# A change to a kernel

A Trainium2 kernel in raw Bass. Each change is traced through the code before it is run; then its result is given, and at the end why.

## The inputs

From the reference program:

~~~python
D_MODEL = 1024
BATCH = 1
SEQ = 512
DEPTH = 2
N_EVEN = (DEPTH + 1) // 2
N_ODD = DEPTH // 2
DN_ALPHA = (2 * DEPTH) ** 0.25
DN_BETA = (8 * DEPTH) ** -0.25
LN_EPS = 1e-5
RWKV_WIDTH = D_MODEL // 2
RWKV_HEAD_DIM = 64
RWKV_HEADS = RWKV_WIDTH // RWKV_HEAD_DIM
W_LORA = 64
A_LORA = 64
G_LORA = 128
RWKV_GN_EPS = 64e-5
RWKV_COLS = 3 * RWKV_WIDTH + W_LORA + A_LORA + G_LORA
RWKV_SPLITS = [RWKV_WIDTH, 2 * RWKV_WIDTH, 3 * RWKV_WIDTH, 3 * RWKV_WIDTH + W_LORA, 3 * RWKV_WIDTH + W_LORA + A_LORA]
LRU_WIDTH = D_MODEL // 2
LRU_BLOCKS = 8
LRU_BLOCK = LRU_WIDTH // LRU_BLOCKS
LRU_C = 8.0
LRU_CONV = 4
EVEN_IN = RWKV_COLS + 2 * LRU_WIDTH
EVEN_MIX = RWKV_WIDTH + LRU_WIDTH
CONF_WIDTH = D_MODEL // 2
CONF_CONV = 31
SSM_INNER = D_MODEL
SSM_HEAD_DIM = 64
SSM_HEADS = SSM_INNER // SSM_HEAD_DIM
SSM_GROUPS = 2
SSM_HEADS_PER_GROUP = SSM_HEADS // SSM_GROUPS
SSM_STATE = 128
SSM_CONV = 4
SSM_CHUNK = 128
SSM_XBC = SSM_INNER + 2 * SSM_GROUPS * SSM_STATE
N_MEM = 256
~~~

The reference program's inputs, by name, type and shape:

~~~text
x: float32 [1, 512, 1024]
mem: float32 [1, 256, 1024]
ev_w_in: float32 [1, 1024, 2816]
ev_mu: float32 [1, 1792]
ev_w0: float32 [1, 512]
ev_w2: float32 [1, 64, 512]
ev_a0: float32 [1, 512]
ev_a2: float32 [1, 64, 512]
ev_g2: float32 [1, 128, 512]
ev_k_k: float32 [1, 512]
ev_k_a: float32 [1, 512]
ev_r_k: float32 [1, 8, 64]
ev_gn_g: float32 [1, 512]
ev_gn_b: float32 [1, 512]
ev_lru_conv_w: float32 [1, 4, 512]
ev_lru_conv_b: float32 [1, 512]
ev_lru_wa: float32 [1, 8, 64, 64]
ev_lru_ba: float32 [1, 512]
ev_lru_wx: float32 [1, 8, 64, 64]
ev_lru_bx: float32 [1, 512]
ev_lru_lam: float32 [1, 512]
ev_w_out: float32 [1, 1024, 1024]
od_w_in: float32 [1, 1024, 3600]
od_cf_conv_w: float32 [1, 31, 512]
od_cf_conv_b: float32 [1, 512]
od_cf_ln_g: float32 [1, 512]
od_cf_ln_b: float32 [1, 512]
od_ssm_conv_w: float32 [1, 4, 1536]
od_ssm_conv_b: float32 [1, 1536]
od_dt_bias: float32 [1, 16]
od_a_log: float32 [1, 16]
od_d_skip: float32 [1, 16]
od_ssm_norm_g: float32 [1, 1024]
od_w_out: float32 [1, 1536, 1024]
xa_wq: float32 [2, 1024, 1024]
xa_wk: float32 [2, 1024, 1024]
xa_wv: float32 [2, 1024, 1024]
xa_wo: float32 [2, 1024, 1024]
ffn_w1: float32 [2, 1024, 4096]
ffn_w2: float32 [2, 4096, 1024]
ln_mix_g: float32 [2, 1024]
ln_mix_b: float32 [2, 1024]
ln_mem_g: float32 [2, 1024]
ln_mem_b: float32 [2, 1024]
ln_ffn_g: float32 [2, 1024]
ln_ffn_b: float32 [2, 1024]
~~~

## The kernel

This version passes the check below. Parts that the changes do not touch are left out, as marked.

~~~python
from collections import deque
from contextlib import ExitStack
import concourse.bass as bass
from concourse import mybir
F32 = mybir.dt.float32
F32R = mybir.dt.float32r
ALU = mybir.AluOpType
ACT = mybir.ActivationFunctionType
AX_X = mybir.AxisListType.X
P = 128
T = 512
D = 1024
# ... lines 13 to 16 left out
CHUNK = 1024
# ... lines 18 to 25 left out
QUARTERS = 4
RC = 64
# ... lines 28 to 46 left out
for _l in range(2):
# ... lines 48 to 50 left out
    for _q in range(QUARTERS):
        STREAM += [(f"up{_l}_{_q}", 8), (f"down{_l}_{_q}", 14)]
FIRST = {}
_n = 0
for _name, _count in STREAM:
    FIRST[_name] = _n
    _n += _count
N_CHUNKS = _n
PRODUCTS = [("a11", "b11", "x", None), ("s3", "t3", "y", None), ("s2", "t2", "x", 0), ("a12", "b21", "z", None),
            ("s1", "t1", "x", 2), ("a22", "t4", "y", 1), ("s4", "b22", "x", 4)]
ADDED_TO = [(0, 0), (1, 1), (1, 0), (0, 0), (1, 1), (1, 0), (0, 1)]
BANK_PAIR = {"z": 0, "y": 2, "x": 4}
B_BLOCK = {"b11": 0, "b21": 2, "b12": 4, "b22": 6}
FREED_BY = {"b21": 6, "b12": 8, "b11": 10, "b22": 12}
EXTRA_SLOTS = 2
T_ORDER = ("t3", "t2", "t1", "t4")
# ... lines 67 to 72 left out
for _name, _count in STREAM:
    _down = _name.startswith("down")
# ... lines 75 to 89 left out
NTH_PLAIN = {_c: _n for _n, _c in enumerate(PLAIN)}
DOWN_OF = {FIRST[f"down{_l}_{_q}"] + _i: (QUARTERS * _l + _q, _i) for _l in range(2) for _q in range(QUARTERS) for _i in range(14)}
# ... lines 92 to 107 left out
for _l in range(2):
# ... lines 109 to 135 left out
    for _q in range(QUARTERS):
        TILES += [(f"up{_l}_0", 2), (f"lnt{_l}_1", 1), (f"up{_l}_0", 6)] if _q == 0 else [(f"up{_l}_{_q}", 8)]
        TILES += [(f"down{_l}_{_q}", 6)]
# ... lines 139 to 166 left out
for _name, _count in TILES:
# ... lines 168 to 170 left out
    _seen[_kind] = _seen.get(_kind, 0) + (14 if _kind == "down" else _count)
# ... lines 172 to 177 left out
for _l in range(2):
    for _q in range(QUARTERS):
        for _n, _i in enumerate((7, 8, 11, 12, 13, 14)):
            RELEASED[f"down{_l}_{_q}", _n + 1] = _i
# ... lines 182 to 187 left out
def build(nc, x_tok, x_feat, mem_feat, weights, vectors, lora, lru_w, ln_rows, out):
    with ExitStack() as ctx:
# ... lines 190 to 261 left out
        XT_ = [pair(h_at, 2), pair(h_at, 3)]
# ... lines 263 to 265 left out
        def both(rows, first, second, *inner):
            one = mix[rows, (first - h_at) // 4:(first - h_at) // 4 + 1]
            return bass.AP(one.tensor, one.offset, [one.ap[0], ((second - first) // 4, 2), *inner])
# ... lines 269 to 285 left out
        t2 = sb("t2", [P, 2, CHUNK], at=stage_at)
        t3 = sb("t3", [P, 2, CHUNK], at=lora_at)
# ... lines 288 to 296 left out
        T_OPERAND = {"t1": b_raw[:, 4:6], "t2": t2[:], "t3": t3[:], "t4": b_raw[:, 0:2]}
        def b_block(name, m):
            return b_raw[:, B_BLOCK[name] + m]
# ... lines 300 to 303 left out
        def raw_chunk(c):
# ... lines 305 to 308 left out
            return b_block(name, i % 2) if name in B_BLOCK else T_OPERAND[name][:, i % 2]
# ... lines 310 to 361 left out
        def done_of(r, c):
            return small[:, r + 16 * c:r + 16 * c + 16]
        GROWTH, CROOT, RROOT = 0, 202, 206
        assert place["at"] <= nc.sbuf_usable_end and after_p1 + 20992 <= mix_end
        ps = [ctx.enter_context(nc.psum_tensor(f"bank{i}", [P, 512], F32)) for i in range(8)]
        sems = {}
        def S(name):
            if name not in sems:
                sems[name] = ctx.enter_context(nc.semaphore(name))
            return sems[name]
        def V(name, i):
            c = VEC[name] + i
            return vec[:, c:c + 1]
        def bank(stg, i):
            return ps[BANK[stg, i]]
        def of(stg, suffix, n):
            return S(FAMILY[stg] + suffix), BEFORE[stg] + n
        def made(kind, n):
            return S("mixer_mm"), MADE[kind][n - 1]
        def out_sem(stg, n):
            return of(stg, "_out", RELEASED.get((stg, n), n))
        landed = [S(f"w_landed{i}") for i in range(W_SLOTS)]
        part_in = [S(f"part_in{i}") for i in range(4)]
        def block_in(name, d):
            return part_in[B_BLOCK[name] // 2], 16 * (d + 2)
        def operand_ready(suffix, n):
            return S("x_" + suffix), 4 + n
        block = ctx.enter_context(nc.Block())
        def bc(ap, n):
            return ap.unsqueeze(2).to_broadcast([ap.shape[0], ap.shape[1], n])
        def mid(ap, n):
            return ap.unsqueeze(1).to_broadcast([ap.shape[0], n, ap.shape[1]])
        @block.sync
        def _(sp):
            sp.dma_start(stage[:, 0:2], x_feat[:, 0:2]).then_inc(part_in[0], 16)
            sp.dma_start(w_raw[:, 0], weights[0]).then_inc(landed[0], 16)
            for i in range(1, 4):
                sp.dma_start(stage[:, 2 * i:2 * i + 2], x_feat[:, 2 * i:2 * i + 2]).then_inc(part_in[i], 16)
            sp.dma_start(w_raw[:, 1], weights[1]).then_inc(landed[1], 16)
            sp.dma_start(vec[:], vectors).then_inc(S("vec_in"), 16)
            sp.dma_start(lora_sb[:], lora).then_inc(S("const_in"), 16)
            sp.dma_start(lru_sb[:], lru_w).then_inc(S("const_in"), 16)
            ln_at = {FIRST["out0"] + 6: 0, FIRST["up0_0"] + 2: 1, FIRST["up0_3"] + 4: 2,
                     FIRST["out1"] + 9: 3, FIRST["up1_0"] + 2: 4, FIRST["up1_3"] + 4: 5}
            blocks_at = {FIRST[f"up{l}_{q}"] + 2: QUARTERS * l + q for l in range(2) for q in range(QUARTERS)}
            for c in PLAIN[2:]:
                if RAW_PREV[c] is not None:
                    sp.wait_ge(S("w_split"), RAW_PREV[c] + 1)
                sp.dma_start(w_raw[:, RAW[c]], weights[SOURCE[c]]).then_inc(landed[RAW[c]], 16)
                if c in blocks_at:
                    d = blocks_at[c]
                    l, q = divmod(d, QUARTERS)
                    if q == 0:
                        sp.wait_ge(S("pv_mm"), 8 * (l + 1))
                    for name in FREED_BY:
                        if q:
                            sp.wait_ge(S("w_split"), FIRST[f"down{l}_{q - 1}"] + FREED_BY[name] + 2)
                        n = B_BLOCK[name]
                        two = weights[DOWN_SOURCE[d] + n:DOWN_SOURCE[d] + n + 2].rearrange("c p w -> p c w")
                        sp.dma_start(b_raw[:, n:n + 2], two).then_inc(part_in[n // 2], 16)
                if c == FIRST["out0"] + 5:
                    sp.wait_ge(S("ro_mm"), 2)
                    sp.dma_start(h[:], x_tok).then_inc(S("h_moved"), 16)
                if c in ln_at:
                    n = ln_at[c]
                    if n == 0:
                        sp.wait_ge(S("mix_done"), 1)
                    if n:
                        sp.wait_ge(S("h_ready"), NT * n)
                    sp.dma_start(gb[:], ln_rows[n:n + 1].to_broadcast([P, 2, D])).then_inc(S("gb_in"), 16)
                if c == FIRST["in1"] + 8:
                    sp.wait_ge(S("h_ready"), NT * 3)
                    sp.dma_start(spill, h[:]).then_inc(S("h_moved"), 16)
                if c == FIRST["out1"] + 2:
                    sp.wait_ge(S("h_moved"), 32)
                    sp.wait_ge(*made("sy", 8))
                    sp.dma_start(h[:], spill).then_inc(S("h_moved"), 16)
            for t in range(NT - 1):
                sp.wait_ge(S("rows_shifted"), t + 1)
                sp.dma_start(out[:, t], h[:, t]).then_inc(S("stored"), 16)
            for half in range(2):
                part = slice(half * HALF, half * HALF + HALF)
                sp.wait_ge(S("out_rows"), half + 1)
                sp.dma_start(out[:, NT - 1, part], h[:, NT - 1, part]).then_inc(S("stored"), 16)
            sp.wait_ge(S("stored"), 16 * (NT + 1))
        @block.gpsimd
        def _(pool):
            def fill(t, value):
                pool.memset(t, value).then_inc(S("pool_step"), 1)
                fill.n += 1
                pool.wait_ge(S("pool_step"), fill.n)
            fill.n = 0
            def sel(t, op, base, pattern, mult, fillv, inner=None):
                pool.affine_select(out=t, in_=t, compare_op=op, fill=fillv, base=base, pattern=pattern,
                                   channel_multiplier=mult).then_inc(S("pool_step"), 1)
                fill.n += 1
                pool.wait_ge(S("pool_step"), fill.n)
            fill(ident[:], 0.0)
            sel(ident[:], ALU.not_equal, 0, [[-1, P]], 1, 1.0)
            fill(ones[:], 1.0)
            fill(bdones[:], 0.0)
            fill(bdones[0:64, 0:64], 1.0)
            fill(bdones[64:128, 64:128], 1.0)
            pool.tensor_scalar(center[:], bdones[:], -1.0 / RD, None, ALU.mult).then_inc(S("pool_step"), 1)
            fill.n += 1
            pool.wait_ge(S("pool_step"), fill.n)
            pool.tensor_tensor(center[:], center[:], ident[:], ALU.add).then_inc(S("pool_step"), 1)
            fill.n += 1
            pool.wait_ge(S("pool_step"), fill.n)
            fill(lastrow[:], 0.0)
            sel(lastrow[:], ALU.not_equal, -(P - 1), [[0, P]], 1, 1.0)
            fill(m_tri[:], 1.0)
            sel(m_tri[:], ALU.is_ge, 0, [[1, SC]], -1, 0.0)
            fill(eye2[:], 0.0)
# ... lines 476 to 487 left out
                sel(view, ALU.is_equal, 0, [[-2, RC // 2], [0, 2]], 1, 0.0)
                sel(view, ALU.is_ge, -1, [[0, RC // 2], [1, 2]], 0, 0.0)
            for v in range(1, 6):
                n = 1 << v
                for q in range(2):
                    rows = slice(RC * q, RC * q + RC)
                    view = m_lev[rows, v].rearrange("p (b u) -> p b u", u=2 * n)
                    sel(view, ALU.is_ge, -n, [[-2 * n, RC // (2 * n)], [0, 2 * n]], 1, 0.0)
                    sel(view, ALU.is_ge, 2 * n - 1, [[2 * n, RC // (2 * n)], [0, 2 * n]], -1, 0.0)
                    sel(view, ALU.is_ge, n - 1, [[0, RC // (2 * n)], [-1, 2 * n]], 0, 0.0)
            fill(m_scan[:], 1.0)
            fill(m_scan[:].rearrange("p (c t) -> p c t", t=RC)[:, :, 0:1], 0.0)
            fill(eps[:], LN_EPS)
            fill(small[:], 0.0)
            pool.memset(small[:, 250:251], GN_EPS).then_inc(S("masks"), 1)
            def differences(b):
                pool.wait_ge(S("r_cum"), b + 1)
                pool.tensor_tensor(s_dec[:], s_cum[:], s_dec[:], ALU.subtract).then_inc(S("r_diff"), 1)
                cum = s_cum[:].rearrange("p j (c t) -> p (j c) t", t=RC)
                pool.tensor_tensor(KH[b][:].rearrange("p j (c t) -> p (j c) t", t=RC),
                                   bc(dend[:, b].rearrange("p j c -> p (j c)"), RC), cum, ALU.subtract)\
                    .then_inc(S("r_diff"), 1)
            def r_times_k(b):
                pool.wait_ge(S("r_k"), b + 1)
                pool.tensor_tensor(BON[b][:], p0[:, 2 * b:2 * b + 2, PAD:PW], p0[:, 4 + 2 * b:6 + 2 * b, PAD:PW],
                                   ALU.mult).then_inc(S("r_rk"), 1)
            def clear(ap, n):
                pool.memset(ap, 0.0).then_inc(S("yt_zero"), 1)
            differences(0)
            r_times_k(0)
            differences(1)
            r_times_k(1)
            pool.wait_ge(S("chunk_done"), 22)
            clear(yt_(0, 1), 0)
            clear(yt_(1, 1), 0)
            pool.wait_ge(*made("rprod", 8))
            clear(yt_(0, 2), 0)
            pool.wait_ge(*made("rprod", 16))
            clear(yt_(1, 2), 0)
            for j in range(4):
                pool.wait_ge(S("lru_out"), 2 * j + 2)
                pool.tensor_tensor(lc[:, j], lc[:, j], li[:, j], ALU.mult).then_inc(S("l_gx"), 1)
                if j:
                    for b in range(2):
                        pool.wait_ge(*made("rz", 2 * j - 1 + b))
                        clear(yt_(b, j + 2), 0)
            for b in range(2):
                pool.wait_ge(*made("ryt", 9 + b))
                pool.tensor_tensor(M_[b][:].rearrange("p j (c t) -> p (j c) t", t=RC),
                                   bc(dend[:, b].rearrange("p j c -> p (j c)"), RC), mid(eye2[:], 2 * NRC),
                                   ALU.mult).then_inc(S("r_diag"), 1)
            def probabilities(l):
                for n in range(8):
                    pool.wait_ge(S("p_inverse"), 8 * l + n + 1)
# ... lines 542 to 547 stand in the diff
            fill(causal[:], 0.0)
            sel(causal[:], ALU.is_ge, 0, [[0, NSC], [1, SC]], -1, -1e30)
            pool.tensor_copy(causalr[:], causal[:].rearrange("p c t -> p (c t)")).then_inc(S("pool_step"), 1)
            fill.n += 1
            pool.wait_ge(S("pool_step"), fill.n)
            for n in range(1, 4):
                pool.tensor_tensor(heads16[:], heads16[:] if n > 1 else ident[:, 0:16], ident[:, 32 * n:32 * n + 16], ALU.add)\
                    .then_inc(S("pool_step"), 1)
                fill.n += 1
# ... lines 557 to 562 stand in the diff
                    pool.memset(to_sums[:], -1.0).then_inc(S("masks"), 1)
                    pool.tensor_copy(from_sums[:], ones[0:HK, 0:1].to_broadcast([HK, T])).then_inc(S("masks"), 1)
                for n in range(1, POOL_TAPS):
                    added = (POOL_TAPS - 1) * j + n
                    pool.wait_ge(S("c_prod"), POOL_TAPS * j + n + 1)
                    pool.tensor_tensor(cacc2[:, j % 2], cacc2[:, j % 2], cprod[:, added % 2], ALU.add)\
                        .then_inc(S("pool_add"), 1)
                    pool.wait_ge(S("pool_add"), added)
            pool.wait_ge(S("h_moved"), 32)
            pool.wait_ge(S("s_dtee"), 1)
            for n in range(6):
                c, q = divmod(n, 2)
                pool.wait_ge(S("sxt_out"), n + 1)
                if n >= 2:
                    pool.wait_ge(*made("sst", n - 1))
                cols = slice(q * 512, q * 512 + 512)
                pool.tensor_tensor(xdtd[:, q].rearrange("p (h v) -> p h v", v=64),
                                   xdt(c)[:, cols].rearrange("p (h v) -> p h v", v=64),
                                   bc(stm[:, 2, c, 8 * q:8 * q + 8], 64), ALU.mult).then_inc(S("s_xdtd"), 1)
            def counted(ins, n):
                ins.then_inc(S("pool_add"), 1)
                pool.wait_ge(S("pool_add"), 4 * (POOL_TAPS - 1) + n)
            def rows(hp):
                if hp >= 3:
                    pool.wait_ge(*made("sbc", 2 * hp - 4))
                else:
                    pool.wait_ge(S("s_sums"), 3)
                for q in range(2):
                    counted(pool.tensor_scalar(head_sums[hp % 3][:, q], to_sums[:], heads16[0:HK, 2 * hp + q:2 * hp + q + 1],
                                               None, ALU.mult), ROWS_BY_POOL[hp] - 1 + q)
            def add_squares(hp):
                pool.wait_ge(S("s_ysq"), hp + 1)
                total = p1[:, XS + hp // 4 * 4, PAD:PW]
                counted(pool.tensor_tensor(total, total, p1[:, XS + hp, PAD:PW], ALU.add), SQUARES_ADDED[hp])
            rows(2)
            for j in range(1, 4):
                pool.wait_ge(S("c_sq"), j + 1)
                counted(pool.tensor_tensor(csq[:, 0], csq[:, 0], csq[:, j], ALU.add), VARIANCE_ADDED - 3 + j)
            rows(4)
            rows(6)
            add_squares(1)
# ... lines 604 to 609 stand in the diff
                pool.tensor_tensor(h[:, t], h[:, t], gb[:, 1], ALU.add).then_inc(S("rows_shifted"), 1)
        @block.tensor
        def _(pe):
            def take(stg, i):
                if AFTER[stg, i]:
                    pe.wait_ge(*out_sem(*AFTER[stg, i]))
                return bank(stg, i)
            def mm3(o, whi, wlo, xhi, xlo, first, last):
                pe.matmul(o, whi, xlo, start=first, stop=False)
                pe.matmul(o, wlo, xhi, start=False, stop=False)
                return pe.matmul(o, whi, xhi, start=False, stop=last)
            def feature_major(stg, count, xhi, xlo, n, ready_hi=None, ready_lo=None, first_alone=False, last_tile=None,
                              between={}, place=None):
                c0 = FIRST[stg]
                banks = {}
                def begin(i):
                    banks[i] = take(*place[i]) if place else take(stg, i)
                    pe.wait_ge(S("w_hi_done"), c0 + i + 1)
                def product(i, k, w, x, first=False, last=False):
                    return pe.matmul(banks[i][:, 0:n], w(c0 + i)[:, k * P:k * P + P], x[:, k, 0:n], start=first, stop=last)
                def low_weights(i):
                    pe.wait_ge(S("w_split"), c0 + i + 1)
                    for k in range(KD):
                        last = product(i, k, lo_slot, xhi, last=k == KD - 1)
                    last.then_inc(S("chunk_done"), 1)
                def whole(i):
                    begin(i)
                    for k in range(KD):
                        product(i, k, hi_slot, xhi, first=k == 0)
                        product(i, k, hi_slot, xlo)
                    low_weights(i)
                start = 0
                if first_alone:
                    begin(0)
                    for m in range(KD // 2):
                        two = (2 * m, 2 * m + 1)
                        pe.wait_ge(*ready_hi(2 * m))
                        for k in two:
                            product(0, k, hi_slot, xhi, first=k == 0)
                        pe.wait_ge(*ready_lo(2 * m))
                        for k in two:
                            product(0, k, hi_slot, xlo)
                        if m == 0:
                            pe.wait_ge(S("w_split"), c0 + 1)
                        for k in two:
                            last = product(0, k, lo_slot, xhi, last=k == KD - 1)
                    last.then_inc(S("chunk_done"), 1)
                    start = 1
                elif ready_hi:
                    begin(0)
                    for k in range(KD + 1):
                        if k < KD:
                            pe.wait_ge(*ready_hi(k))
                            product(0, k, hi_slot, xhi, first=k == 0)
                            if k == 0:
                                pe.wait_ge(S("w_split"), c0 + 1)
# ... lines 666 to 683 left out
            def token_major(stg, tiles, kts, xhi, xlo, ready=None, between=None, by_token=False, slot=range(12)):
                n_half = kts // 2
                for half in range(2):
# ... lines 687 to 693 left out
                    for i in range(n_half - together):
# ... lines 695 to 703 left out
                        pe.wait_ge(S("w_split"), c0 + i + 1)
# ... lines 705 to 709 left out
                    for t in range(tiles):
# ... lines 711 to 715 left out
                        if t == 0:
                            pe.wait_ge(S("w_split"), c0 + n_half)
# ... lines 718 to 770 left out
            def within_chunks(b):
                alpha, nbh, kh, rho, nbt, kt, v_ = operands(b)
                pe.wait_ge(S("r_ops"), b + 1)
                for n, lhs in enumerate([nbh, kh]):
                    for j in range(2):
                        o = [take(f"rprod{b}", 4 * n + 2 * j + q) for q in range(2)]
                        for m in range(NT):
                            for q in range(2):
                                feat = slice(RD * q, RD * q + RD)
                                for c in (2 * m, 2 * m + 1):
                                    right = both(feat, rho_at(b, j) + c * RC * 4, alpha_at(b, j) + c * RC * 4, (1, RC))
                                    last = pe.matmul(o[q][rows_(c), m * P:m * P + P], lhs[feat, j, c * RC:c * RC + RC],
                                                     right, start=True, stop=True)
                                if m == NT - 1:
                                    last.then_inc(S("mixer_mm"), 1)
                for n, src in enumerate([alpha, nbt, kt, v_]):
# ... lines 787 to 817 left out
            def level_z(b, v):
# ... lines 819 to 823 left out
                left, right = (XT_[b], y_) if v < 5 else (y_, XT_[b])
                o = take(f"rz{b}_{v}", 0)
                for j in range(2):
                    last = each(lambda c, q, tok, feat, cf, ct: pe.matmul(
                        compact(o, j, c, q, n), left[tok, j, ct], halves(right[tok, j, ct], n, v < 5),
                        start=True, stop=True))
                last.then_inc(S("mixer_mm"), 1)
            def solved(b):
                for j in range(2):
                    for half in range(2):
                        o = take(f"rgt{b}", 2 * j + half)
                        for m in (0, 1):
                            for q in range(2):
                                for c in (4 * half + 2 * m, 4 * half + 2 * m + 1):
                                    ct, at = cols_(c, q), cols_(c, q).start * 4
                                    right = both(rows_(c), act_unit(7 + 4 * b, j) + at, alpha_at(b, j) + at, (1, RC))
                                    last = pe.matmul(o[rows_(c), (2 * m + q) * P:(2 * m + q) * P + P],
                                                     XT_[b][rows_(c), j, ct], right, start=True, stop=True)
                        last.then_inc(S("mixer_mm"), 1)
            def transitions(b):
                pe.wait_ge(*out_sem(f"rgt{b}", 4))
                for j in range(2):
                    o = [take(f"rat{b}", 2 * j + s) for s in range(2)]
                    for m in range(NT):
                        for c in (2 * m, 2 * m + 1):
                            s = c % 2
                            for q in range(2):
                                ct, at = cols_(c, q), cols_(c, q).start * 4
                                right = both(rows_(c), h_at + (2 * b + j) * 2048 + at, act_unit(4 * b, j) + at, (1, RC))
                                last = pe.matmul(o[s][RD * q:RD * q + RD, m * P:m * P + P], KH[b][rows_(c), j, ct], right,
# ... lines 854 to 856 left out
            def scan():
# ... lines 858 to 864 left out
                def states_from_tokens():
                    for i in range(4):
                        take("rst", i)
                    for m in range(NT):
                        for jj in range(4):
                            b, j = divmod(jj, 2)
                            kt, v_ = operands(b)[5:7]
                            for n, (lhs, rhs) in enumerate([(kt, v_), (NBT[b], NBH[b])]):
# ... lines 873 to 881 left out
                def outputs_from_tokens(m):
# ... lines 883 to 885 left out
                    for jj in range(4):
                        b, j = divmod(jj, 2)
                        v_ = operands(b)[6]
                        for n, (lhs, rhs) in enumerate([(PRB[b], NBH[b]), (PRK[b], v_)]):
# ... lines 890 to 1191 left out
            def seven_products(l, q):
                stg, d = f"down{l}_{q}", QUARTERS * l + q
                for j, (_, _, pair, after) in enumerate(PRODUCTS):
# ... lines 1195 to 1206 left out
                    if q == QUARTERS - 1 and j >= 5:
# ... lines 1208 to 1210 left out
                        for t in range(2):
# ... lines 1212 to 1214 left out
                            if t == 0:
                                pe.wait_ge(S("w_split"), c0 + 2)
# ... lines 1217 to 1223 left out
                    for m in range(2):
# ... lines 1225 to 1236 left out
                        pe.wait_ge(S("w_split"), c0 + m + 1)
# ... lines 1238 to 1243 left out
            def mlp(l):
                for q in range(QUARTERS):
# ... lines 1246 to 1277 left out
        @block.scalar
        def _(act):
# ... lines 1280 to 1286 left out
            def done(ins, name):
                counts[name] = counts.get(name, 0) + 1
                ins.then_inc(S(name), 1)
                act.wait_ge(S(name), counts[name])
            def split(upto):
                while n_split[0] < min(upto, N_CHUNKS):
# ... lines 1293 to 1295 left out
                    else:
                        d, i = DOWN_OF[c]
                        name = PRODUCTS[i // 2][1]
                        if name in B_BLOCK:
                            act.wait_ge(*block_in(name, d))
                        else:
                            act.wait_ge(S("t_sum"), 8 * d + 2 * T_ORDER.index(name) + i % 2 + 1)
# ... lines 1303 to 1569 left out
            def mlp(l):
                def operand(d, j):
# ... lines 1572 to 1574 left out
                    if n >= 2:
                        before, at = divmod(n - 2, 7)
                        act.wait_ge(S("chunk_done"), FIRST[f"down{before // QUARTERS}_{before % QUARTERS}"] + 2 * at + 2)
                    done(act.activation(a_hi[:, n % 2], A_OPERAND[name], ACT.Copy), "x_hi")
                for q in range(QUARTERS):
                    up, down, d = f"up{l}_{q}", f"down{l}_{q}", QUARTERS * l + q
# ... lines 1581 to 1593 left out
                    for j in range(7):
                        c = FIRST[down] + 2 * j
                        if q == QUARTERS - 1 and j >= 5:
# ... lines 1597 to 1653 left out
            for i in range(29):
# ... lines 1655 to 1658 left out
                elif stg == "dtin":
                    done(act.activation(p1[0:16, DT, PAD:PW], bank(stg, n)[0:16], ACT.Identity,
                                        bias=vec[0:16, VEC["dtb"]:VEC["dtb"] + 1]), "dtin_out")
                elif stg == "xbc":
                    ssd_first(n)
                elif stg == "zin":
# ... lines 1665 to 1774 left out
        @block.vector
        def _(dve):
# ... lines 1777 to 1784 left out
            def done(ins, name):
                counts[name] = counts.get(name, 0) + 1
                ins.then_inc(S(name), 1)
                dve.wait_ge(S(name), counts[name])
            def f(ap):
                return ap.bitcast(F32)
            def split(upto):
                while n_split[0] < min(upto, N_CHUNKS):
                    c = n_split[0]
                    dve.wait_ge(S("w_hi_done"), c + 1)
                    dve.tensor_tensor(lo_slot(c), raw_chunk(c), f(hi_slot(c)), ALU.subtract).then_inc(S("w_split"), 1)
# ... lines 1796 to 1802 left out
            def tt(o, a, b_, op):
                return dve.tensor_tensor(o, a, b_, op)
            def stt(o, a, s, b_, op0, op1):
                return dve.scalar_tensor_tensor(out=o, in0=a, scalar=s, in1=b_, op0=op0, op1=op1)
            MUL, ADD, SUB = ALU.mult, ALU.add, ALU.subtract
            for i in range(4):
# ... lines 1809 to 1811 left out
                done(tt(act_lo[:, two], stage[:, two], f(act_hi[:, two]), SUB), "x_split")
# ... lines 1813 to 1823 left out
            def running_decay(b):
                dve.wait_ge(S("rdec_out"), 2 * b + 2)
                for j in range(2):
                    step(dve.tensor_tensor_scan(s_cum[:, j], m_scan[:], s_dec[:, j], 0.0, MUL, ADD))
                cum = s_cum[:].rearrange("p j (c t) -> p j c t", t=RC)
                done(dve.tensor_copy(dend[:, b], cum[:, :, :, RC - 1]), "r_cum")
            def keys(b):
                k_ = p0[:, 4 + 2 * b:6 + 2 * b, PAD:PW]
                dve.wait_ge(S("ra_out"), 2 * b + 2)
                for j in range(2):
                    step(dve.tensor_scalar(BON[b][:, j], s_a[:, j], V("ka", 2 * b + j),
                                           small[:, 84 + 2 * b + j:85 + 2 * b + j], MUL, ADD))
# ... lines 1836 to 1864 left out
            def convolution(j):
                x_ = p0[:, 14 + j]
                step(dve.tensor_scalar(lc[:, j], x_[:, 1:1 + T], V("lcw", j), V("lcb", j), MUL, ADD))
                for k in range(1, 4):
                    ins = stt(lc[:, j], x_[:, 1 + k:1 + k + T], V("lcw", 4 * k + j), lc[:, j], MUL, ADD)
# ... lines 1870 to 1873 left out
            for i in range(22):
# ... lines 1875 to 1877 left out
                if i < 14:
                    dve.wait_ge(S("r_in"), i + 1)
                    cur = p0[:, tile, PAD + 1:PW]
                    done(stt(cur, bank(stg, n)[:, 0:T - 1], V("mu", tile), cur, MUL, ADD), "in_out")
                if i == 5:
                    scaled_keys(0)
                    dve.wait_ge(S("masks"), 1)
                    step(dve.tensor_scalar(small[:, 84:88], vec[:, VEC["ka"]:VEC["ka"] + 4], -1.0, 1.0, MUL, ADD))
# ... lines 1886 to 1916 left out
            def masked_products(b):
                masks = m_two[:].unsqueeze(2).to_broadcast([P, 2, NT, RC])
                for n in range(8):
                    kind, j, q = n // 4, n // 2 % 2, n % 2
                    dve.wait_ge(*made("rprod", 8 * b + n + 1))
                    first, second = (act_unit(u + 4 * b, j) + q * RC * 4 for u in ((0, 6), (1, 7))[kind])
                    done(tt(both(slice(0, P), first, second, (P, NT), (1, RC)),
                            bank(f"rprod{b}", n)[:].rearrange("p (m s u) -> p s m u", s=2, u=RC), masks, MUL), "rprod_out")
            def first_level(b, first, last):
                for j in range(first, last):
                    step(tt(three(XT_[b][:, j]), three(M_[b][:, j]), mid(m_lev[:, 0], NRC), MUL))
                    step(tt(three(XT_[b][:, j]), three(XT_[b][:, j]), mid(eye2[:], NRC), ADD))
# ... lines 1929 to 1952 left out
            def level_z(b, v):
# ... lines 1954 to 1956 left out
                done(tt(view, view, bank(f"rz{b}_{v}", 0)[:].rearrange("p (b n) -> p b n", n=n), ADD), "rz_out")
                if v < 5:
                    done(dve.transpose(XT_[b][:], NBH[b][:]), "r_xt")
            def lru_variance(j):
# ... lines 1961 to 1964 left out
                done(stt(li[:, j], li[:, j], 1.0, lt[:], ADD, MUL), "l_var")
            def lru_scan(j):
# ... lines 1967 to 1969 left out
                step(dve.tensor_tensor_scan(li[:, j], a_, lc[:, j], 0.0, MUL, ADD))
                done(tt(a_, li[:, j], p0[:, 18 + j, PAD:PW], MUL), "l_mix")
            def added(b):
                dve.wait_ge(S("r_diag"), b + 1)
                for n in range(4):
# ... lines 1975 to 1977 left out
                    done(tt(view, view, bank(f"rat{b}", n)[:].rearrange("p (m s u) -> p s m u", s=2, u=RC), ADD), "rat_out")
# ... lines 1979 to 1992 left out
            def lru_lo(k):
                dve.wait_ge(S("mix_hi"), k + 1)
                done(tt(act_lo[:, SLOT0[k]], p0[:, YT0[k], PAD:PW], f(act_hi[:, SLOT0[k]]), SUB), "mix_lo")
            def heads(ap):
                return ap.rearrange("p (h v) -> p h v", v=RD)
            def group_variance(m):
                dve.wait_ge(S("r_osq"), 2 * m + 2)
                done(dve.tensor_reduce(small[:, 48 + 8 * m:56 + 8 * m], heads(zsq[:, m % 2]), AX_X, ADD), "r_gvar")
# ... lines 2001 to 2021 left out
            for jj in range(4):
# ... lines 2023 to 2026 left out
                done(stt(y_, bank("rback", jj)[:], V("gng", jj), BON[jj // 2][:, jj % 2], MUL, ADD), "rback_out")
# ... lines 2028 to 2030 left out
                if jj:
                    dve.wait_ge(S("mix_hi"), 4 + jj)
                    done(tt(act_lo[:, 3 + jj], p0[:, jj - 1, PAD:PW], f(act_hi[:, 3 + jj]), SUB), "mix_lo")
            dve.wait_ge(S("mix_hi"), 8)
            done(tt(act_lo[:, 7], p0[:, 3, PAD:PW], f(act_hi[:, 7]), SUB), "mix_lo")
# ... lines 2036 to 2042 left out
            def shift_rows(n, t):
                done(tt(h[:, t], h[:, t], gb[:, 1], ADD), "h_ready")
            def normalise(n, t):
                row, mean, scale = h[:, t], lnmv[:, t, 0:1], lnsd[:, t:t + 1]
                if n == 5:
                    parts = [slice(half * HALF, half * HALF + HALF) for half in range(2)]
                    dve.wait_ge(S("gain_in"), 4)
                    if t < NT - 1:
                        for half, part in enumerate(parts):
                            step(stt(row[:, part], row[:, part], mean, bank("gain", half)[:], SUB, MUL))
# ... lines 2053 to 2055 left out
                    for half, part in enumerate(parts):
                        step(stt(row[:, part], row[:, part], mean, bank("gain", half)[:], SUB, MUL))
# ... lines 2058 to 2060 left out
                        done(stt(row[:, part], row[:, part], scale, bank("gain", 2 + half)[:], MUL, ADD), "out_rows")
# ... lines 2062 to 2066 left out
                else:
                    done(dve.tensor_scalar(row, row, mean, scale, SUB, MUL), "ln_last")
            def residual(stg, half, first, final=None):
                cols = slice(half * HALF, half * HALF + HALF)
                for t in range(NT):
# ... lines 2072 to 2076 left out
                    if first:
                        ins = stt(h[:, t, cols], h[:, t, cols], ALPHA, bank(stg, half * NT + t)[:], MUL, ADD)
                    else:
                        ins = tt(h[:, t, cols], h[:, t, cols], bank(stg, half * NT + t)[:], ADD)
                    done(ins, FAMILY[stg] + "_out")
                    if final is not None:
                        step(dve.bn_stats(lnst[:, t, 6 * half:6 * half + 6], h[:, t, cols]))
                        if half:
# ... lines 2085 to 2087 left out
                            elif t:
# ... lines 2089 to 2108 left out
            def feature_lo(l, which, k):
# ... lines 2110 to 2116 left out
                else:
                    step(dve.tensor_scalar(tmp, bank(stg, k)[:], V("lng", c), V("lnb", c), MUL, ADD))
                done(tt(act_lo[:, k], tmp, f(act_hi[:, k]), SUB), "lnt_out")
            def memory(l):
                dve.wait_ge(S("mem_hi"), l + 1)
                n8 = 8 * MEM
                done(tt(aux_lo[:].rearrange("p a t -> p (a t)")[:, 0:n8], stage[:].rearrange("p a t -> p (a t)")[:, 0:n8],
                        f(aux_hi[:].rearrange("p a t -> p (a t)")[:, 0:n8]), SUB), "mem_split")
            def attention(l):
                split(FIRST[f"k{l}"] + W_SLOTS)
                for i in range(8):
                    chunk(f"k{l}", i)
                    dve.wait_ge(*of(f"k{l}", "_hi", i + 1))
                    done(tt(k_lo[:, i], bank(f"k{l}", i)[:, 0:MEM], f(k_hi[:, i]), SUB), "k_out")
                for half in range(2):
# ... lines 2132 to 2136 left out
                    for m in range(2):
                        cols = slice(half * HALF, half * HALF + HALF)
                        dve.wait_ge(*of(f"v{l}", "_hi", 2 * half + m + 1))
                        done(tt(v_lo[:, m, cols], bank(f"v{l}", 2 * half + m)[:], f(v_hi[:, m, cols]), SUB), "v_out")
# ... lines 2141 to 2145 left out
                                           -1.0 / 16, None, MUL), "p_max")
                def inverse_sums(first, last):
                    for n in range(first, last):
                        dve.wait_ge(*of(f"s{l}", "_out", n + 1))
                        done(dve.reciprocal(small[:, 176 + 2 * n:178 + 2 * n], small[:, 144 + 2 * n:146 + 2 * n]),
                             "p_inverse")
                def probs_lo(hp, first, last):
                    for t in range(first, last):
                        dve.wait_ge(*of(f"pt{l}_{hp}", "_hi", t + 1))
                        dst = slice(t * P, t * P + P)
                        at = slice(4 + 4 * hp, 8 + 4 * hp)
                        done(tt(act_lo[:, at, dst], bank(f"pt{l}_{hp}", t)[:].rearrange("p (a t) -> p a t", a=4),
                                f(act_hi[:, at, dst]), SUB), "pt_out")
                def values_lo(hp, first, last):
                    for n in range(first, last):
                        dve.wait_ge(*of(f"pv{l}_{hp}", "_hi", n + 1))
                        i = 4 * hp + n
                        done(tt(act_lo[:, i], bank(f"pv{l}_{hp}", n)[:], f(act_hi[:, i]), SUB), "pv_out")
                for i in range(8):
                    chunk(f"q{l}", i)
                    dve.wait_ge(*of(f"q{l}", "_hi", i + 1))
                    done(tt(aux_lo[:, i], bank(f"q{l}", i)[:], f(aux_hi[:, i]), SUB), "q_out")
                    if i == 5:
                        row_max(0)
                        row_max(1)
                    if i == 6:
                        inverse_sums(0, 2)
                        row_max(2)
                        row_max(3)
                inverse_sums(2, 4)
                probs_lo(0, 0, 2)
                row_max(4)
                row_max(5)
                row_max(6)
                inverse_sums(4, 5)
                probs_lo(0, 2, 4)
                inverse_sums(5, 6)
                row_max(7)
                inverse_sums(6, 7)
                split(FIRST[f"wo{l}"] + W_SLOTS)
                inverse_sums(7, 8)
                values_lo(0, 0, 2)
                probs_lo(1, 0, 2)
                values_lo(0, 2, 3)
                probs_lo(1, 2, 4)
                values_lo(0, 3, 4)
                values_lo(1, 0, 4)
                for half in range(2):
                    for i in range(4 - half):
                        (chunk if i < 3 - half else ahead)(f"wo{l}", 4 * half + i)
                        if half == 0:
                            scale_rows(3 * l, i)
                            shift_rows(3 * l, i)
                    residual(f"wo{l}", half, True, 3 * l + 1)
# ... lines 2200 to 2213 stand in the diff
                    done(tt(a_lo[:, n % 2], A_OPERAND[PRODUCTS[j][0]], f(a_hi[:, n % 2]), SUB), "x_split")
                def add_product(q, j):
                    stg, d = f"down{l}_{q}", QUARTERS * l + q
                    rows, half = ADDED_TO[j]
                    cols = slice(half * HALF, half * HALF + HALF)
                    for n in range(2):
                        t = 2 * (1 - rows) + n
                        if n == 0:
                            dve.wait_ge(S("down_mm"), 7 * d + j + 1)
                        else:
                            dve.wait_ge(S("chunk_done"), FIRST[stg] + 2 * j + 2)
                        o = bank(stg, BANK_PAIR[PRODUCTS[j][2]] + n)[:]
                        if q == 0 and ADDED_TO.index((rows, half)) == j:
                            ins = stt(h[:, t, cols], h[:, t, cols], ALPHA, o, MUL, ADD)
                        else:
                            ins = tt(h[:, t, cols], h[:, t, cols], o, ADD)
                        done(ins, "down_out")
                        if q == QUARTERS - 1 and j >= 3:
                            step(dve.bn_stats(lnst[:, t, 6 * half:6 * half + 6], h[:, t, cols]))
                            if j >= 5:
                                done(dve.bn_aggr(lnmv[:, t], lnst[:, t]), "ln_var")
                                normalise(3 * l + 2, t)
                def rows(t):
                    scale_rows(3 * l + 1, t)
                    shift_rows(3 * l + 1, t)
                for q in range(QUARTERS):
                    up, down, d = f"up{l}_{q}", f"down{l}_{q}", QUARTERS * l + q
                    for i in range(8):
# ... lines 2242 to 2257 stand in the diff
                    for j in range(7):
                        if j:
                            add_product(q, j - 1)
                        if 1 <= j < 6:
                            operand_lo(d, j + 1)
                        if j == 0:
                            dve.wait_ge(*of(up, "_out", 8))
                            done(tt(a_block(1, 0), a_block(1, 0), a_block(1, 1), ADD), "s_sum")
                            done(tt(a_block(0, 0), a_block(1, 0), a_block(0, 0), SUB), "s_sum")
                        if q == 0 and j == 1:
                            rows(1)
                        for m in range(2):
                            if q < QUARTERS - 1 or j < 5 or (j == 5 and m == 0):
                                split(made_ahead(FIRST[down] + 2 * j + m))
                        if j == 3:
                            done(tt(a_block(0, 1), a_block(0, 1), a_block(0, 0), SUB), "s_sum")
                add_product(QUARTERS - 1, 6)
                if l == 0:
                    split(FIRST["in1"] + 2)
            dve.wait_ge(S("h_moved"), 16)
            for half in range(2):
                for i in range(4):
                    (chunk if i < 3 else ahead)("out0", 4 * half + i)
                    if half and i == 0:
                        memory(0)
                residual("out0", half, True, 0)
            attention(0)
            mlp(0)
            for k in range(KD):
                feature_lo(0, 2, k)
            def conf_taps(first, last):
                for n in range(first, last):
                    j, k = divmod(n, DVE_TAPS)
                    k += POOL_TAPS + 1
                    at = CP - (CONF_TAPS - 1) + k
                    acc = bank("cacc", j)[:]
                    dve.wait_ge(S("c_first"), j + 1)
                    step(stt(acc, cu[:, j, at:at + T], V("ccw", 4 * k + j), acc, MUL, ADD))
            def conf_sum(j):
                dve.wait_ge(S("pool_add"), (POOL_TAPS - 1) * (j + 1))
                done(tt(cacc[:, j], bank("cacc", j)[:], cacc2[:, j % 2], ADD), "cacc_out")
            def ssd_conv(m):
                x_, d_ = bank("xbc", m), sconv[:, m % 2]
                dve.wait_ge(S("s_first"), m + 1)
                for k in range(1, 4):
                    ins = stt(d_[:, k:T], x_[:, 0:T - k], V("scw", 12 * (3 - k) + m), d_[:, k:T], MUL, ADD)
                    if k < 3:
                        step(ins)
                    else:
                        done(ins, "xbc_out")
            def taps_by(i):
                at = [0, 0, 0, 3, 8, 13, 18, 22, 26, 29, 30, 31, 32]
                return at[i] if i < 13 else min(32 + 2 * (i - 12), 3 * DVE_TAPS) if i < 22 else min(3 * DVE_TAPS + 4 * (i - 21), 4 * DVE_TAPS)
            def by_head(ap):
# ... lines 2312 to 2317 left out
            def next_state(c):
                for g in range(2):
# ... lines 2320 to 2324 left out
                    done(tt(nxt, nxt, by_head(bank("sst", 2 * c + g)[:]), ADD), "sst_out")
# ... lines 2326 to 2333 left out
            for i in range(29):
# ... lines 2335 to 2354 left out
                if i == 10:
# ... lines 2356 to 2358 left out
                    step(stt(sdt[:, 0], raw, 0.0, sdt[:, 0], ALU.max, ADD))
                    step(dve.tensor_scalar(raw, sdt[:, 0], small[0:16, 200:201], -1.0, MUL, MUL))
                    done(dve.tensor_tensor_scan(sdt[:, 1], m_scan[0:16], raw, 0.0, MUL, ADD), "s_acum")
# ... lines 2362 to 2366 left out
                if i == 16:
                    dve.wait_ge(S("masks"), 4)
                    dve.wait_ge(S("s_sums"), 2)
                    done(tt(to_sums[32:48], sdt[:, 1], f(sums_hi[:]), SUB), "s_alo")
                if i == 18:
                    dve.wait_ge(S("slast_out"), 1)
                    done(tt(stm[:, 2], stm[:, 3], stm[:, 1], SUB), "s_dte")
# ... lines 2374 to 2376 left out
                if i == 27:
                    next_state(2)
                    dve.wait_ge(*made("c", 1))
                    for j in range(4):
                        ins = stt(cacc[:, j], bank("cmean", 0)[:], -1.0 / 512, cacc[:, j], MUL, ADD)
# ... lines 2382 to 2401 left out
            def mix_lo(first, last):
                for i in range(first, last):
                    dve.wait_ge(S("mix_hi"), 8 + i - 3)
                    done(tt(act_lo[:, i], p1[:, YT1[i], PAD:PW], f(act_hi[:, i]), SUB), "mix_lo")
            def conf_lo(j):
                dve.wait_ge(S("conf_hi"), j + 1)
                done(tt(act_lo[:, j], cacc[:, j], f(act_hi[:, j]), SUB), "mix_lo")
# ... lines 2409 to 2418 left out
            for hp in range(8):
                dve.wait_ge(*made("sy", hp + 1))
                xs, z_ = p1[:, XS + hp, PAD:PW], p1[:, ZS + hp, PAD:PW]
                done(stt(xs, xs, V("dsk", hp), bank(f"sy{hp}", 0)[:], MUL, ADD), "sy_out")
# ... lines 2423 to 2451 left out
def kernel(**inputs):
# ... lines 2453 to 2461 left out
        k, _ = w.shape
# ... lines 2463 to 2468 left out
    for l in range(2):
# ... lines 2470 to 2479 left out
        for q in range(QUARTERS):
# ... lines 2481 to 2497 left out
    for m, name in enumerate(["ev_lru_wa", "ev_lru_wx"]):
# ... lines 2499 to 2520 left out
~~~

## The check

Each version is built for the chip and then run in the instruction-level simulator with its race detector on. The run must end, and the outputs must be finite and agree with the reference within bounds. A version can fail by a data race, a semaphore race, a deadlock, NaN or inf, wrong values, a read of memory that it has not written, or a refusal by the build. The simulator fills memory that was never written with NaN and refuses most reads of bytes that still belong to an earlier tile. The race detector takes semaphore waits and drains, with what follows from them, as order. Queue order serves between TensorE's matmuls and transposes, except in the row-tile case below; on another engine it does not order a compute instruction's write after an earlier compute instruction's read, whatever the distance. It also counts as data races, when nothing orders them, two engines on one PSUM bank and 32-partition quadrant, reads included; two matmuls from different row tiles of one tiling mode into one bank and quadrant; and two Pool instructions in which different Q7 cores both read or both write the same 16 partitions, the cores being counted from each operand's start partition. A wait on an engine's compute instruction covers its earlier compute instructions. Most reads of SBUF or PSUM bytes last written under another tensor's name are refused, padding included.

## Change 1, to the kernel above

~~~diff
--- before.py
+++ after.py
@@ -542,6 +542,25 @@
                     inverse = small[:, 176 + 2 * n:178 + 2 * n]
                     pr = stage[:, n].rearrange("p (q m) -> p q m", q=2)
                     pool.tensor_tensor(pr, pr, bc(inverse, MEM), ALU.mult).then_inc(S("p_ready"), 1)
+            def block_sums(l):
+                terms = {"t3": ("b22", "b12", ALU.subtract), "t2": ("b11", "t3", ALU.add),
+                         "t1": ("b12", "b11", ALU.subtract), "t4": ("b21", "t2", ALU.subtract)}
+                operand_of = {"t3": 2, "t2": 4}
+                for q in range(QUARTERS):
+                    d = QUARTERS * l + q
+                    for n, name in enumerate(T_ORDER):
+                        first, second, op = terms[name]
+                        for block in (first, second):
+                            if block in B_BLOCK:
+                                pool.wait_ge(*block_in(block, d))
+                        if name == "t4":
+                            pool.wait_ge(S("w_split"), FIRST[f"down{l}_{q}"] + 2)
+                        elif q and name in operand_of:
+                            pool.wait_ge(S("w_split"), FIRST[f"down{l}_{q - 1}"] + operand_of[name] + 2)
+                        for m in range(2):
+                            right = b_block(second, m) if second in B_BLOCK else T_OPERAND[second][:, m]
+                            pool.tensor_tensor(T_OPERAND[name][:, m], b_block(first, m), right, op).then_inc(S("t_sum"), 1)
+                        pool.wait_ge(S("t_sum"), 8 * d + 2 * n + 2)
             pool.wait_ge(S("mix_done"), 1)
             fill(m_scan[:], 1.0)
             fill(m_scan[:].rearrange("p (c t) -> p c t", t=SC)[:, :, 0:1], 0.0)
@@ -557,6 +576,7 @@
                 pool.wait_ge(S("pool_step"), fill.n)
             pool.tensor_copy(identr[:], ident[:]).then_inc(S("masks"), 1)
             probabilities(0)
+            block_sums(0)
             for j in range(4):
                 if j == 2:
                     pool.wait_ge(S("cval_out"), 4)
@@ -604,6 +624,7 @@
             for hp in (2, 3, 5, 6):
                 add_squares(hp)
             probabilities(1)
+            block_sums(1)
             for t in range(NT - 1):
                 pool.wait_ge(S("ln_rows"), 10 + t + 1)
                 pool.wait_ge(S("gb_in"), 16 * 6)
@@ -2200,14 +2221,6 @@
                 for k in range(KD):
                     feature_lo(l, 1, k)
             def mlp(l):
-                def block_sum(d, name, m):
-                    terms = {"t3": (("b22", "b12"), SUB, None), "t2": (("b11",), ADD, "t3"), "t1": (("b12", "b11"), SUB, None),
-                             "t4": (("b21",), SUB, "t2")}[name]
-                    for block in terms[0]:
-                        dve.wait_ge(*block_in(block, d))
-                    first = b_block(terms[0][0], m)
-                    second = T_OPERAND[terms[2]][:, m] if terms[2] else b_block(terms[0][1], m)
-                    done(tt(T_OPERAND[name][:, m], first, second, terms[1]), "t_sum")
                 def operand_lo(d, j):
                     n = 7 * d + j
                     dve.wait_ge(*operand_ready("hi", n + 1))
@@ -2242,16 +2255,11 @@
                         if i == 0 and q:
                             add_product(q - 1, 6)
                         split(made_ahead(FIRST[up] + i))
-                        if 1 <= i < 4:
-                            for m in range(2):
-                                block_sum(d, T_ORDER[i - 1], m)
                         if i == 4:
                             dve.wait_ge(*of(up, "_out", 4))
                             done(tt(s3[:], a_block(0, 0), a_block(1, 0), SUB), "s_sum")
                             operand_lo(d, 0)
                         if i == 6:
-                            for m in range(2):
-                                block_sum(d, "t4", m)
                             operand_lo(d, 1)
                         if q == 0 and i >= 5:
                             rows((2, 3, 0)[i - 5])
~~~

### Trace

1. The diff, in order.
 - Pool gains `block_sums(l)`. It waits on `part_in` (through `block_in`), `w_split` and `t_sum`, and writes `t3` (at `lora_at`), `t2` (at `stage_at`), `t1` in `b_raw[:, 4:6]` and `t4` in `b_raw[:, 0:2]`.
 - `block_sums(0)` follows `probabilities(0)`.
 - `block_sums(1)` follows `probabilities(1)`.
 - The Vector `block_sum` is removed, with its `block_in` waits and its `done(..., "t_sum")`.
 - Its calls at up-chunk `i` = 1, 2, 3 and 6 are removed.

2. Counting of `t_sum`. Per `d` there are four names with two increments each, so 8 per quarter. The Scalar engine waits for `8 * d + 2 * T_ORDER.index(name) + i % 2 + 1`. For d=0, t3 gives 1 and 2, t2 gives 3 and 4, t1 gives 5 and 6, t4 gives 7 and 8. For d=7, t4 gives 63 and 64. Pool's own `8 * d + 2 * n + 2` matches, and after the removal Pool is the only printed incrementer. The numbering agrees.

3. Operand legality. All operands are fp32 SBUF slices `[P, CHUNK]`, and add and subtract are elementwise on Pool. No PSUM is touched, which the Trainium skill's PSUM page forbids to this engine. Every operand starts at partition 0, so each Q7 core reads and writes its own 16 partitions. `t2` reads `t3`, and `t4` reads `t2`, only after the `t_sum` wait that ends the preceding name.

4. Could Pool hang? `block_sums(0)` stays in Pool's queue through quarter 3 of layer 0, before the convolution additions. Those serve layer 1's mixer, so nothing printed in `mlp(0)` needs them. For q=0, t3 waits `part_in` 32: 16 from `x_feat` and 16 from the first block DMA. The t4 wait `FIRST["down0_0"] + 2` needs only the two b11 chunks to be split, and those need no sum. For q=1, t3 waits on quarter 0's splits, which need sums already emitted. No cycle appears.

5. Are the new writes safe against earlier readers?
 - `t3` for q≥1 waits for `w_split` at `FIRST[down q-1] + 4`. Product 1 is t3, on chunks 2 and 3, so its last raw read is covered.
 - `t2` is product 2, on chunks 4 and 5, and the wait is +6. That is covered too.
 - `t1` overwrites b12, which is not in `PRODUCTS`; its other reader is Pool's t3, already waited.
 - `t4` overwrites b11, chunks 0 and 1. The wait is `FIRST + 2`, and the Vector subtraction waits for `w_hi_done` first, so the rounding read is covered as well. Pool's t2 and t1 reads of b11 were waited.
 - At q=0, `t2` lies where `stage` held probabilities. The block DMAs start after `pv_mm` reaches `8 * (l + 1)`, and Pool waits for those DMAs, so TensorE's earlier reads of `stage` are behind it. The users of `lora_at` between layers are partly left out.

6. Now the reverse direction: do block reloads wait for Pool's new reads? The sync queue waits `FIRST[f"down{l}_{q - 1}"] + FREED_BY[name] + 2` before overwriting each block. With F the first chunk of the previous down stage:
 - b12: F+10. Chunk 9 is t1, whose rounding waited for t1's `t_sum`; so t3 and t1, the readers of b12, are finished.
 - b11: F+12. Chunk 11 is t4, so every reader is finished.
 - b22: F+14. t3 read it, and t3 finished before chunk 2 was rounded.
 - b21: F+8. Chunks 6 and 7 are b21 itself. But `t4` also reads it: `"t4": ("b21", "t2", ALU.subtract)`.

7. Does `w_split` ≥ F+8 imply that t4 has read b21? Splits 0 to 7 follow the order b11, t3, t2, b21. The Scalar waits up to chunk 7 ask `t_sum` for at most `8 * d + 4`, which is t2. t1 first matters at chunk 8 and t4 at chunk 10. Pool's t4 waits only for events before it (`block_in`, `w_split` F+2) and signals nothing that chunk 7 needs. So nothing here orders Pool's read before the DMA's write.

8. What ordered it before? `block_sum(d, "t4", m)` ran on the Vector engine at up-chunk 6, with `done` waiting for completion. The b21 splits follow later on that same queue, in the down loop, so `w_split` F+8 was evidence that t4 was done. Moving t4 to Pool removes that evidence, while `FREED_BY["b21"]` stays 6.

9. Could another wait on the sync queue close it? The block DMA sits behind the chunk DMA of `FIRST[up q] + 2`, which waits for `w_split` at `RAW_PREV[c] + 1`. If only two raw slots existed, the predecessor would be up-chunk 0 of the same quarter, split after all 14 down chunks, t4 included, and the read would be covered. The `RAW` table is left out. The printed evidence points the other way: `landed` has `W_SLOTS` semaphores indexed by `RAW[c]`; chunks from `PLAIN[2:]` are tested for a missing predecessor, so the third or a later one has a fresh slot; and the staged values 6, 8, 10, 12 would be pointless if that earlier wait covered everything. With three or four slots the predecessor is a chunk of up q-1, before the down stage, and gives no order.

10. A concrete trip, d=0 to d=1. Pool finishes t1 and starts t4 on b21. Scalar and Vector engines handle chunks 6 and 7 directly from b21 and raise `w_split` to F+8. The sync queue then issues the DMA into `b_raw[:, 2:4]` for d=1. Pool's t4 for d=0 may still be pending or reading. In practice the sums probably come early, so values may survive; a detector that follows waits still sees an unordered read and write.

11. Other semaphore effects. The same missing order lets d=1's increment of `part_in[1]` come while Pool's `block_in("b21", 0)` wait for 32 is formally open. That is a secondary symptom of the same gap, on the same block.

12. Weighing. Counts, operands and forward hazards close. The b21 reload against Pool's t4 read is left open by every printed wait, except for the unseen slot table, which probably does not close it. The forecast is a data race, on SBUF `b_raw[:, 2:4]`, between the sync DMA and the Pool read.

Verdict before the run: it fails with a data race (chance of passing: 22 in 100).

### Result

The version failed with a data race.

~~~text
RaceCondition: Single-core race (core 0)
WRITE(b_raw_95) without proper synchronization with prior op READ(b_raw_95) which is Pool instruction #112, but this WRITE is only synchronized with Pool instructions through #109. The current op is SDMA packets on HWDGE queue of SP (qSPDynamicHW) engines 0,1,2,3,4,5,6,7,8,9,10,11,12,13,14,15 (#87 on engine 0).
Prior Instruction I-842 :  PL TensorTensor wait:S[w_split]>=72 out=[dt.float32@b_raw_95_set:[[8192, 128], [1, 1024]]] in=[dt.float32@b_raw_95_set+2048:[[8192, 128], [1, 1024]], dt.float32@t2_96_set:[[2048, 128], [1, 1024]]] op=AluOpType.subtract  update:S[t_sum]++1
Current Instruction I-290 :  SP DMACopy wait:S[w_split]>=78 out=[dt.float32@b_raw_95_set+2048:[[8192, 128], [1024, 2], [1, 1024]]] in=[dt.float32@weights_set+11534336:[[1024, 128], [131072, 2], [1, 1024]]] queue=qSPDynamicHW mode=Copy oob_is_err=True cce_op=AluOpType.bypass single_packet=False ant_dge_precooked=True  update:S[part_in1]+=16
~~~

## Trying a fix

Steps 6 to 8 found this fault. `w_split` >= 72 on I-842 is t4's F+2, so F is 70; I-290's 78 is F+8, the b21 reload. Its coverage through Pool #109 stops short of t4's read, #112. The reload needs a wait that counts t4: `t_sum` at `8 * d`.

~~~diff
--- before.py
+++ after.py
@@ -414,4 +414,6 @@
                     if q == 0:
                         sp.wait_ge(S("pv_mm"), 8 * (l + 1))
+                    else:
+                        sp.wait_ge(S("t_sum"), 8 * d)
                     for name in FREED_BY:
                         if q:
~~~

At `8 * d`, both t4 halves of quarter d-1 have completed, so their b21 reads and the preceding `part_in` waits lie before every reload. No cycle appears: those sums need only blocks already loaded and splits to F+2, fewer than the F+8 already awaited here. The remaining risk is a left-out load into `stage` between layers, which may follow t2's split but not Pool's t4 read of `t2`, or another user of `lora_at`. Chance of passing: 77 in 100.

The patched version passed the check.

The run confirms that the wait closes the reported pair and that no other fault appears; the patched version was not run on a chip. The patch cures the fault and keeps all the sums on Pool. It gives up a refill ahead of t4 for b21, and also for b12, whose own wait at F+10 counted no more than t1 but whose DMA now stands behind the new wait in the sync queue. The new wait serves only q > 0; d=4 takes the `pv_mm` branch, where `probabilities(1)` stands after `block_sums(0)` in Pool's queue and most likely carries the order through TensorE lines that are left out. The doubts about `stage` and `lora_at` were guesses at left-out lines, and the check reported neither.

## Why change 1 failed

The check's rule decides the case: a DMA's write must be ordered after Pool's earlier read by waits and drains, with what follows from them. Before the change t4 ran on Vector, with `done` waiting, and Vector also raises `w_split`, so that count likely carried t4 with it (`made_ahead` is not printed). A chip could be harmed: the Trainium skill's overview calls unsynced access to the same memory a real hazard, and a late t4 would subtract from the next quarter's weights.

The trace in hindsight. The forecast was right, and step 7 decided it.

One slip: step 6 says "t3 finished before chunk 2 was rounded". Chunk 2 waits only for `8 * d + 1`, t3's first half; chunk 3 waits for `8 * d + 2`. The b22 finding stands.

Step 9 rested on the left-out slot table; the result settles that no such wait orders the pair. Step 8's claim that the b21 splits came later "in the down loop" depends on the unprinted `made_ahead`. Step 11 is wrong to call the `part_in[1]` increment a symptom of the gap. An increment that a `wait_ge` did not count is safe when it is ordered after the increments that the wait counted. Scalar waits for the same count of 32 before it rounds chunk 6, and `w_split` at F+8 follows that, so the d=1 increment comes after the counted ones even without the patch.

To carry over. When a computation that reads a buffer moves to another engine, check every refill of that buffer: a semaphore raised by the old engine may have covered the read only through that engine's own order.
